# A change to a kernel

A Trainium2 kernel in raw Bass. Each change is traced through the code before it is run; then its result is given, and at the end why.

## The inputs

From the reference program:

~~~python
D_MODEL = 1024
BATCH = 1
SEQ = 512
DEPTH = 2
DEC_BATCH = 8
DEC_SEQ = 16
PAST_LEN = 512
CHUNK = 64
Q_BLOCK = 128
MIX_DIM = D_MODEL
D_FF = 2816
FFN_RES = 0.5
EPS = 1e-6
MLA_HEADS = 8
MLA_NOPE = 64
MLA_ROPE = 32
MLA_V = 64
MLA_Q_LORA = 256
MLA_KV_LORA = 128
ROPE_THETA = 10000.0
MLA_SCALE = (MLA_NOPE + MLA_ROPE) ** -0.5
ML_HEADS = 4
ML_DK = 64
ML_DV = 64
ML_CONV = 4
HG_HEADS = 4
HG_DK = 64
HG_DV = 64
SPLIT_SIZES = (MLA_Q_LORA, MLA_KV_LORA, MLA_ROPE,
               2 * ML_HEADS * ML_DK, ML_HEADS * ML_DV, ML_HEADS * ML_DV, ML_HEADS, ML_HEADS,
               HG_HEADS * HG_DK, HG_HEADS * HG_DK, HG_HEADS * HG_DV, HG_HEADS * HG_DV)
IN_DIM = sum(SPLIT_SIZES)
kernel_name = 'hybrid_stream_mla_mlstm_hgrn2_step'
~~~

The reference program's inputs, by name, type and shape:

~~~text
x_prompt: float32 [1, 512, 1024]
x_sample: float32 [8, 16, 1024]
cache_ckv: float32 [2, 8, 512, 128]
cache_kpe: float32 [2, 8, 512, 32]
state_mlstm_c: float32 [2, 8, 4, 64, 64]
state_mlstm_n: float32 [2, 8, 4, 64]
state_mlstm_m: float32 [2, 8, 4]
state_mlstm_conv: float32 [2, 8, 3, 512]
state_hgrn: float32 [2, 8, 4, 64, 64]
ln_gains: float32 [2, 6, 1024]
w_ffn_in: float32 [2, 2, 1024, 5632]
w_ffn_out: float32 [2, 2, 2816, 1024]
w_in: float32 [2, 1024, 2472]
w_out: float32 [2, 1024, 1024]
mla_q_norm: float32 [2, 256]
mla_kv_norm: float32 [2, 128]
mla_w_uq: float32 [2, 256, 768]
mla_w_uk: float32 [2, 128, 8, 64]
mla_w_uv: float32 [2, 128, 8, 64]
ml_conv_w: float32 [2, 4, 512]
ml_conv_b: float32 [2, 512]
ml_gate_bias: float32 [2, 2, 4]
hg_lb_raw: float32 [2, 256]
hg_norm: float32 [2, 64]
~~~

## The kernel

This version passes the check below. Parts that the changes do not touch are left out, as marked.

~~~python
from contextlib import ExitStack
import numpy as np
import concourse.bass as bass
from concourse import mybir
F32 = mybir.dt.float32
F32R = mybir.dt.float32r
U8 = mybir.dt.uint8
ACT = mybir.ActivationFunctionType
ALU = mybir.AluOpType
AX_X = mybir.AxisListType.X
P = 128
LAYERS, D, DFF = 2, 1024, 2816
TP, NSEQ, TS = 512, 8, 16
T = TP + NSEQ * TS
HALF = T // 2
KD = D // P
# ... lines 17 to 31 left out
PART_AT = [sum(PARTS[:p]) + p * DOWN for p in range(len(PARTS))]
# ... lines 33 to 47 left out
    return DEEP - 1 if n == WOUT + OUT_UNITS - 1 else n % 2
LOADED_BY = [buffer_of(n) for n in range(UNITS)]
LOADS = [LOADED_BY.count(b) for b in range(DEEP)]
LOAD_INC = 64
C_CQ, C_CKV, C_KPE, C_QK, C_V, C_O, C_I, C_F = 0, 256, 384, 416, 928, 1184, 1440, 1444
C_HQ, C_HF, C_HI, C_HG = 1448, 1704, 1960, 2216
PRE_ADD, POST_ADD = KD - 1, 11
SWEPT = KD // 2
QUARTERS = KD // 2
BLK = QUARTERS * P
PRODUCTS = ((0, True), (2, True), (1, False), (0, False), (1, False), (3, True), (2, False))
LASTP = len(PRODUCTS) - 1
GROUPS = (slice(0, 1), slice(1, 3), slice(3, 5), slice(5, 6), slice(6, 7))
# ... lines 61 to 66 left out
XC_SUM, XC_LO4 = (0, 1, 4, 5), 2 * QUARTERS
SQ_PRE = {0: 0, 1: 20, 2: 40}
SQ_POST = {0: 8, 1: 28, 2: 48}
EVICT_AT = {0: 0, 1: 4, 2: 6}
HALF_AT = {0: 0, 1: 4, 2: 6}
FIRST_LAST = {0: FFN_UNITS - 1, 1: FFN1 - 1, 2: UNITS - 1}
# ... lines 73 to 79 stand in the diff
G_LN, G_Q, G_KV, G_CW, G_CB, G_END = 0, 48, 50, 51, 67, 71
NB_COLS = G_END - G_Q
LEVELS = (64, 32, 16, 8, 4, 2, 1)
NLEV = len(LEVELS) + 1
# ... lines 84 to 118 left out
    def __init__(self, sem, per_layer, credit=0):
        self.sem, self.per_layer, self.credit = sem, per_layer, credit
    def nth(self, l, k):
        return self.sem, l * self.per_layer + (k + 1 + self.credit)
class Step:
    def __init__(self, event, k):
        self.event, self.sem, self.k = event, event.sem, k
    def nth(self, l, k):
        return self.event.nth(l, self.k + k)
class Chain:
    def __init__(self, eng, sem):
        self.eng, self.sem, self.n = eng, sem, 0
# ... lines 131 to 134 left out
def encoder(nc, A, O):
# ... lines 136 to 139 left out
    def sem(name):
        return ctx.enter_context(nc.semaphore(name))
# ... lines 142 to 144 left out
    def event(name, per_layer, credit=0):
        return Event(sem(name), per_layer, credit)
    X = tile(ctx, "x", [P, KD, T])
    Y = tile(ctx, "y", [P, KD, T])
# ... lines 149 to 183 left out
    GB = tile(ctx, "gb", [P, 2, T])
    UB = tile(ctx, "ub", [P, 2, T])
    R = tile(ctx, "r", [P, T])
    IDENT = tile(ctx, "ident", [P, P])
    ONES = tile(ctx, "ones", [P, P])
# ... lines 189 to 195 left out
    PS = ctx.enter_context(nc.psum_tensor("ps", [P, 8, 512], F32))
    SY, SX = UB[:, 0, :], UB[:, 1, :]
# ... lines 198 to 296 left out
    ROPET, SWAP, PAIR, KPT = UB[NOPE:P, 0, :], UB[0:QK, 1, 0:P], UB[NOPE:P, 1, P:P + ROPE], GB
# ... lines 298 to 313 left out
    y45 = Y[:, 4:6, :].rearrange("p c t -> p (c t)")
# ... lines 315 to 319 left out
    BC, KK = HF, Y[:, 6:8, :]
    ZA, ZL, ZE = Y[:, 0:2, :], Y[:, 2:4, :], Y[:, 4:6, :]
    loaded = [sem(f"loaded{b}") for b in range(DEEP)]
    hi_ready = sem("hi_ready")
    lo_ready = sem("lo_ready")
    unit_done = sem("unit_done")
    drained = sem("drained")
    setup_in = sem("setup_in")
    xio_ps, xio_sb = sem("xio_ps"), sem("xio_sb")
    unit_half, y_half = event("unit_half", 10), event("y_half", 10)
    sq_ready = event("sq_ready", 60)
    sq_added = event("sq_added", 3 * POST_ADD, 1)
    pre_added = event("pre_added", 3 * PRE_ADD)
    ms_ready = event("ms_ready", 9)
    r_ready = event("r_ready", 9)
    x_ready = event("x_ready", 3 * NPC)
    xh_ready = event("xh_ready", 3 * NPC + KD)
    xl_ready = event("xl_ready", 3 * NPC + KD)
# ... lines 338 to 343 left out
    n_x = 2 * QUARTERS + 1
# ... lines 345 to 385 left out
        event(n, TILES) for n in ("nb_ps", "mk_ps", "wexp_sb", "wt_sb", "kw_sb"))
# ... lines 387 to 398 left out
        event(n, TILES) for n in ("kdt_sb", "ho_ps", "hsq_sb", "hrs_sb", "hr_sb", "oo_sb"))
    hup_ps, st_sb = event("hup_ps", 1), event("st_sb", PT_ + 1)
    x_in, xt_act, gained = sem("x_in"), sem("xt_act"), sem("gained")
# ... lines 402 to 414 left out
        b = LOADED_BY[n]
        return loaded[b], (l * LOADS[b] + LOADED_BY[:n + 1].count(b) + i) * LOAD_INC
    def gain(l, g):
        at = l * G_Q + g if g < G_Q else LAYERS * G_Q + l * NB_COLS + g - G_Q
        return PAR[:, at:at + 1]
    def added(stage, k, h):
        return POST_ADD * stage + k + 1 + (3 * h if k >= SWEPT else 0)
    def squared(stage, k, h):
        return SQ_POST[stage] + k + (SWEPT * h if k >= SWEPT else 0)
    def final(l, stage):
        return stage == 2 and l == LAYERS - 1
    def strassen(f, p, q):
        return (f * (len(PARTS) - 1) + p - 1) * HMAX + q
# ... lines 428 to 444 left out
    N1, N2 = slice(0, HALF), slice(HALF, T)
    T123 = [Y[:, 4 + 2 * e:6 + 2 * e, :].rearrange("p c t -> p (c t)")[:, 0:3 * HALF].rearrange("p (n t) -> p n t", n=3)
            for e in range(2)]
    def held(eng):
        eng.sem_inc(passed, 1)
    def blocks_of(tile_, w):
        for h in range(MH):
            yield h, slice(64 * (h % 2), 64 * (h % 2) + 64), h // 2, w * (h % 2)
# ... lines 453 to 463 left out
    def _(sp):
        def load(u, b, pieces, hold=False, behind=2):
            sp.wait_ge(lo_ready, u - behind + 3)
# ... lines 467 to 508 left out
        def mixers(l):
# ... lines 510 to 512 left out
            sp.wait_ge(unit_done, unit(l, PROJ, 0, 9) + 3)
# ... lines 514 to 557 left out
        for dst, src in (
            (PROW[0:96, 0, :], A["ln_gains"].rearrange("l j (c f) -> (l j c) f", f=P)),
            (HROW[:, :], A["hg_norm"].rearrange("l (a v) -> a (l v)", a=1)),
            (ONES[:, :], A["c_ones"]),
# ... lines 562 to 584 left out
    def _(pe):
# ... lines 586 to 595 left out
        def begin(u):
            pe.wait_ge(lo_ready, u + 3)
            pe.wait_ge(drained, u + 1)
        def wide_unit(l, u, j, split_at):
            begin(u)
            for k in range(KD):
                if split_at is not None:
                    pe.wait_ge(*xl_ready.nth(l, split_at + k))
                for part in range(2):
                    mm = halves(j, 4 * j + 2 * part, k, KD, part, XH, XL)
# ... lines 606 to 614 stand in the diff
                    .then_inc(ms_ready.sem, 1)
        def swept_down(l, stage, base, n):
            first = DOWN - SWEPT
            for h in range(2):
                cut = slice(h * HALF, (h + 1) * HALF)
                for i in range(SWEPT):
                    u = unit(l, base, 0, first + i)
                    wh, wl = down_w(first + i, n)
                    if h == 0:
                        pe.wait_ge(lo_ready, u + 3)
# ... lines 625 to 631 left out
                    mm.then_inc(unit_done if h else unit_half.sem, 1)
        def swept_out(l):
            for h in range(2):
                cut = slice(h * HALF, (h + 1) * HALF)
                for j in range(2):
                    if h == 0:
                        begin(unit(l, WOUT, 1, j))
                    for k in range(KD):
                        for part in range(2):
                            col = slice(part * P, (part + 1) * P)
                            mm = three(PS[:, 4 * j + 2 * h + part, 0:HALF], WH[:, j, k, col], WL[:, j, k, col],
                                       XH[:, k, cut], XL[:, k, cut], k == 0, k == KD - 1)
                        if h and j == 0 and k in (2, 3):
                            sum_squares_y(l, 1, 0, k - 2)
                    mm.then_inc(unit_done if h else unit_half.sem, 1)
        def last_down(l, u, n):
            wh, wl = down_w(DOWN - 1, n)
            begin(u)
            for h in range(2):
                cut = slice(h * HALF, (h + 1) * HALF)
# ... lines 652 to 654 left out
                mm.then_inc(unit_done if h else unit_half.sem, 1)
            finish(l, u)
        def finish(l, u):
# ... lines 658 to 661 left out
                mm.then_inc(xio_ps, 1)
            pe.wait_ge(drained, u + 2)
            for t in range(TILES):
                if t >= 2:
                    pe.wait_ge(*((xt_act, KD // 2 + t // 2) if t % 2 else (xio_sb, KD // 2 + t // 2)))
                turned(END_X[t], t, X)
                if t == 2:
                    pe.wait_ge(*sq_added.nth(l, POST_ADD * 2 + KD - 2))
                    pe.wait_ge(*sq_ready.nth(l, SQ_POST[2] + KD))
                    for n in range(TILES):
                        cut = slice(n * P, (n + 1) * P)
                        for k, squares in enumerate((SY, GB[:, 0, :], GB[:, 1, :])):
                            mm = pe.matmul(PS[:, 2, n:n + 1], squares[:, cut], ONES[:, 0:1], start=k == 0, stop=k == 2)
                    mm.then_inc(ms_ready.sem, 1)
            pe.wait_ge(gained, KD)
            for t in range(TILES):
                if t == 0:
                    pe.wait_ge(drained, u + 3)
                elif t == 1:
                    pe.wait_ge(xt_act, KD // 2 + 2)
# ... lines 682 to 686 left out
        def sum_squares_x(l, pre):
            pe.wait_ge(*pre_added.nth(l, PRE_ADD * pre + PRE_ADD - 1))
            for n in range(4):
                mm = pe.matmul(PS[:, n, HALF:HALF + T // 4], ONES[:, :], SX[:, n * (T // 4):(n + 1) * (T // 4)],
# ... lines 691 to 696 left out
        def first_pair(l, base, pre, behind):
            def piece(j, n):
                c, cut = PIECES[n]
                for part in range(2):
                    col = slice(part * P, (part + 1) * P)
                    for h in range(2):
                        if cut == slice(0, T) or cut.start == h * HALF:
# ... lines 704 to 709 left out
            for n in range(LEAD):
                pe.wait_ge(*xl_ready.nth(l, SPLIT_PRE[pre] + n))
# ... lines 712 to 718 left out
            for n in range(LEAD, NPC):
                pe.wait_ge(*xl_ready.nth(l, SPLIT_PRE[pre] + n))
                mm = piece(0, n)
                if n == NPC - 1:
                    mm.then_inc(unit_done, 1)
                    sum_squares_x(l, pre)
                    piece(1, n - 1)
                if n != NPC - 2:
                    mm = piece(1, n)
            mm.then_inc(unit_done, 1)
        def product_x(s, k):
# ... lines 730 to 732 left out
            c, cut = {0: (k, N1), 3: (QUARTERS + k, N1), 5: (k, N2), 6: (QUARTERS + k, N2)}[s]
            return XH[:, c, cut], XL[:, c, cut]
        def strassen_unit(l, u, j, g):
            pe.wait_ge(drained, u + 1)
            for s, (bank, fresh) in enumerate(PRODUCTS):
# ... lines 738 to 747 left out
                if s == 5:
                    pe.wait_ge(lo_ready, u + 3)
# ... lines 750 to 755 left out
                mm.then_inc(unit_done if s == LASTP else pd_ps.sem, 1)
        def down(l, base, n, h_from, stage=None):
# ... lines 758 to 771 left out
            for i in range(2):
                chunk(i, n - 1).then_inc(unit_done, 1)
            ends = stage is not None and final(l, stage)
            for i in range(2, DOWN if stage is None else DOWN - 1 if ends else DOWN - SWEPT):
# ... lines 776 to 778 left out
                mm.then_inc(unit_done, 1)
# ... lines 780 to 798 left out
        def proj(l):
# ... lines 800 to 804 left out
            for i in range(2):
                for j in range(2):
# ... lines 807 to 821 left out
                    mm.then_inc(unit_done, 1)
# ... lines 823 to 1242 left out
        pe.sem_inc(unit_done, CREDIT)
# ... lines 1244 to 1246 left out
        for c in range(KD):
            if c >= 3:
                pe.wait_ge(xt_act if c % 2 == 0 else xio_sb, (c - 3) // 2 + 1)
            if c == 5:
# ... lines 1251 to 1253 left out
                pe.matmul(PS[:, 6, 256:256 + LAYERS * DK], ONES[0:1, :], HROW[:, :], start=True, stop=True)\
# ... lines 1255 to 1261 left out
        pe.wait_ge(xt_act, KD // 2)
# ... lines 1263 to 1284 left out
    ENDS_P, ENDS_S = slice(P - 1, TP, P), slice(TP + TS - 1, T, TS)
    TB = GB
    @block.scalar
    def _(act):
        chain = Chain(act, act_chain)
        def run(out, in_, func, **kw):
            return nc.scalar.activation(out, in_, func, **kw)
        def logarithms():
            nc.scalar.preload_act_table_set("natural_log_exp_and_others")
        def split_hi(l, base, i, j):
            act.wait_ge(*arrived(l, base + j, i))
            act.wait_ge(unit_done, unit(l, base, i, j) + 1)
            run(WH[:, j % 2, :, :], RAWK[:, j % 2, :, :], ACT.Copy).then_inc(hi_ready, 1)
        def split_first_hi(l, base, j, freed):
            act.wait_ge(*arrived(l, base + j))
            act.wait_ge(*freed)
            run(NH[:, j, :, :], RAWK[:, j, :, :], ACT.Copy).then_inc(hi_ready, 1)
        def split_third_hi(l, base):
            u = unit(l, base, 0, 2)
            act.wait_ge(*arrived(l, base + 2))
            act.wait_ge(unit_done, u - 3 + 3)
            run(WH[:, 0, :, :], RAWK[:, 0, :, :], ACT.Copy).then_inc(hi_ready, 1)
        def split_last_out_hi(l):
            act.wait_ge(*arrived(l, WOUT + 3))
            act.wait_ge(unit_done, unit(l, WOUT, 0, 1) + 3)
            run(WH[:, 1, :, :], WRAW3, ACT.Copy).then_inc(hi_ready, 1)
        def stores_done(l):
            act.wait_ge(ml_stored, (l + 1) * 256)
            act.wait_ge(stored, (l + 1) * (16 * LAYER_STORES))
        def inverse_rms_x(l, pre):
            act.wait_ge(*ms_ready.nth(l, 3 * pre))
# ... lines 1316 to 1323 left out
            run(r, r, ACT.Exp, scale=-0.5).then_inc(r_ready.sem, 1)
        def square_last(l, h, u):
            if h:
                act.wait_ge(drained, u + 3)
            else:
                act.wait_ge(*y_half.nth(l, EVICT_AT[2]))
                act.wait_ge(*sq_added.nth(l, POST_ADD * 2 + KD - 2))
            cut = slice(h * HALF, (h + 1) * HALF)
            run(GB[:, 1, cut], Y[:, KD - 1, cut], ACT.Square).then_inc(sq_ready.sem, 1)
        def square_half(l, stage, k, h, evicted):
            act.wait_ge(*evicted)
            act.wait_ge(*sq_added.nth(l, added(stage, k - 2, h)))
            cut = slice(h * HALF, (h + 1) * HALF)
            run(GB[:, k % 2, cut], Y[:, k, cut], ACT.Square).then_inc(sq_ready.sem, 1)
        def norm_ffn(l, stage, u, to, nl, nb):
            def first_half(k):
                square_half(l, stage, k, 0, y_half.nth(l, EVICT_AT[stage] + k - SWEPT))
            split_first_hi(nl, nb, 0, (unit_done, u - 5 + 3))
# ... lines 1342 to 1344 left out
            split_first_hi(nl, nb, 1, (unit_done, u - 5 + 3))
            first_half(7)
            inverse_rms_y(l, stage, 0)
            high_of_x(*to, (l, stage), 0)
            square_half(l, stage, 4, 1, (drained, u - 3 + 3))
            high_of_x(*to, (l, stage), 1)
            square_half(l, stage, 5, 1, (drained, u - 2 + 3))
            high_of_x(*to, (l, stage), 2)
            square_half(l, stage, 6, 1, (drained, u - 1 + 3))
            high_of_x(*to, (l, stage), 3)
            square_half(l, stage, 7, 1, (drained, u + 3))
            high_of_x(*to, (l, stage), 4)
            inverse_rms_y(l, stage, 1)
            for n in range(HALVED, NPC):
                high_of_x(*to, (l, stage), n)
        def norm_out(l, to, nl, nb):
# ... lines 1361 to 1380 stand in the diff
        def finish(l, u):
            def gain_of_y(c):
                run(YG[:, c, :], Y[:, c, :], ACT.Copy, scale=gain(l, 40 + c)).then_inc(gained, 1)
            def tile_of_x(t):
                act.wait_ge(xio_ps, KD + t + 2)
                run(XIO[:, t, :], PS[:, END_X[t]:END_X[t] + 2, :].rearrange("p b n -> p (b n)"), ACT.Copy)\
                    .then_inc(xt_act, 1)
# ... lines 1388 to 1393 left out
            act.wait_ge(*ms_ready.nth(l, 7))
            chain.link(run(RT, PS[:, 2, 0:TILES], ACT.Ln, scale=1.0 / D))
            run(RT, RT, ACT.Exp, scale=-0.5).then_inc(r_ready.sem, 1)
            tile_of_x(3)
        def square_y(l, k, u, stage):
            act.wait_ge(drained, u + 3)
            act.wait_ge(*sq_added.nth(l, POST_ADD * stage + k - 1))
            run(GB[:, k % 2, :], Y[:, k, :], ACT.Square).then_inc(sq_ready.sem, 1)
        def silu(l, j, h, done):
            act.wait_ge(*done)
            run(GB[:, j, :], GB[:, j, :], ACT.Silu).then_inc(silu_ready.sem, 1)
        def high_h(l, j, k, done):
            act.wait_ge(*done)
# ... lines 1407 to 1411 left out
        def group_hi(l, at, q, g, n):
# ... lines 1413 to 1417 left out
            if q == 0:
                act.wait_ge(unit_done, unit(l, at, 0, 0) + FIRST_FREED[n] - 5)
            elif n == G_S4:
                act.wait_ge(unit_done, unit(l, at, 0, q - 1) + 3)
# ... lines 1422 to 1424 left out
        def seed_y(l, stage, f):
# ... lines 1426 to 1428 left out
            run(SY, SY, ACT.Copy, scale=EPS * D / P).then_inc(sq_added.sem, 1)
        def strassen_up(l, f, p, base):
            at, n = base + PART_AT[p], PARTS[p]
            h0 = f * HT + sum(PARTS[:p])
            def gate_2(q):
                act.wait_ge(*gate_ready.nth(l, h0 + q))
                run(GB[:, q % 2, N2], GB[:, q % 2, N2], ACT.Silu).then_inc(silu_ready.sem, 1)
            for q in range(n):
# ... lines 1437 to 1451 left out
                run(GB[:, j, N2], b, ACT.Copy).then_inc(pc_sb.sem, 1)
# ... lines 1453 to 1459 left out
                run(GB[:, j, N1], GB[:, j, N1], ACT.Silu)
# ... lines 1461 to 1469 left out
        def plain_up(l, f, base):
            n, h0 = PARTS[0], f * HT
            for k in range(n):
# ... lines 1473 to 1475 left out
                if k == 3:
                    for i in range(DEEP):
                        split_hi_d(l, base + n, i, n, (unit_done, u + 2 + i // 2))
                silu(l, k % 2, h0 + k, gate_ready.nth(l, h0 + k))
                high_h(l, k % 2, k, (drained, u + 3) if k else h_ready.nth(l, h_at(f)))
                if k:
                    for c in (2 * k - 2, 2 * k - 1)[0:2] if k < 3 else ():
# ... lines 1483 to 1488 stand in the diff
            act.wait_ge(unit_done, unit(l, base, 1, 1) + 3)
            run(XH[:, 0:QUARTERS, N2], T4[:, :, :], ACT.Copy).then_inc(xc_act.sem, 1)
        def down(l, base, n, stage=None, after=None):
            for k in range(DOWN if stage is None else DOWN - 1 if final(l, stage) else DOWN - SWEPT):
                u = unit(l, base, 0, k)
                if k < DOWN - DEEP:
                    split_hi_d(l, base, k + DEEP, n, (unit_done, u + 3))
# ... lines 1496 to 1499 left out
        def ffn(l, f, base):
# ... lines 1501 to 1522 left out
                norm_ffn(l, 0, last, (l, 1), l, PROJ)
            elif l + 1 < LAYERS:
                norm_ffn(l, 2, last, (l + 1, 0), l + 1, FFN0)
# ... lines 1526 to 1534 stand in the diff
                act.wait_ge(*x_ready.nth(residual[0], NPC * residual[1] + n))
            run(XH[:, c, cut], X[:, c, cut], ACT.Copy, scale=gain(l, 16 * pre + c)).then_inc(xh_ready.sem, 1)
            if cut.stop == T:
                square_x(l, c, pre)
        def proj(l):
            for n in range(PROJ_UNITS):
# ... lines 1541 to 1546 left out
                if n == 2:
# ... lines 1548 to 1550 left out
                    run(ZA, ZA, ACT.Ln, bias=ONES[:, 0:1]).then_inc(zl_sb.sem, 1)
                if n == 6:
                    act.wait_ge(*xl_ready.nth(l, SPLIT_PRE[1] + NPC - 1))
                    act.wait_ge(drained, unit(l, PROJ, 0, 5) + 3)
                    act.wait_ge(*rt_ps.nth(l, 0))
                    run(GB[:, :, :], CQ[:, :, :], ACT.Square)
                    run(R[:, :], CKVT[:, :], ACT.Square).then_inc(mla_sq.sem, 1)
# ... lines 1558 to 1560 left out
                if n >= 8:
                    act.wait_ge(*mla_ms.nth(l, n - 8))
                    r = GB[:, n - 8, :]
# ... lines 1564 to 1571 left out
                if n == 4:
                    act.wait_ge(*zd_sb.nth(l, 0))
                    chain.link(run(ZE, ZE, ACT.Exp, scale=-1.0))
                    run(ZE, ZE, ACT.Ln, bias=ONES[:, 0:1]).then_inc(ze_sb.sem, 1)
        def mla(l):
# ... lines 1577 to 1606 left out
            def pair_output(pair):
                act.wait_ge(*ot_ps.nth(l, pair))
                run(Y[:, pair, 0:TP], PS[:, 2, :], ACT.Copy).then_inc(o_sb.sem, 1)
            def gates_in():
                act.wait_ge(stored, l * (16 * LAYER_STORES) + 16 * 4)
                run(R[0:MH, :], MISC[32:32 + MH, :], ACT.Identity, bias=GBIAS[32:36, l:l + 1])
                run(GB[0:MH, 0, :], MISC[0:MH, :], ACT.Identity, bias=GBIAS[0:4, l:l + 1]).then_inc(ga_sb.sem, 1)
            def gates_log():
                act.wait_ge(*gab_sb.nth(l, 0))
                chain.link(run(GB[0:MH, 1, :], GB[0:MH, 1, :], ACT.Exp, scale=-1.0))
                run(GB[0:MH, 1, :], GB[0:MH, 1, :], ACT.Ln, bias=ONES[0:MH, 0:1]).then_inc(gl_sb.sem, 1)
# ... lines 1618 to 1650 left out
            run(Y[0:24, 3, 0:512], PS[0:24, 1, :], ACT.Copy).then_inc(cn_sb.sem, 1)
# ... lines 1652 to 1739 left out
            run(Y[:, 0:4, TP:T], PS[:, 3, :].rearrange("p (c t) -> p c t", t=P), ACT.Copy).then_inc(mla_done.sem, 1)
# ... lines 1741 to 1744 left out
        def recurrent(l):
# ... lines 1746 to 1757 left out
            def inverse_rms(t):
                act.wait_ge(*ho_ps.nth(l, t))
                run(OSQ[:, :, :].rearrange("p h v -> p (h v)"), HOUT, ACT.Square).then_inc(hsq_sb.sem, 1)
# ... lines 1761 to 1763 left out
            def outputs(t):
                act.wait_ge(*ot2_ps.nth(l, t))
                run(Y[:, 4:8, t * P:(t + 1) * P], PS[:, 7, :].rearrange("p (c t) -> p c t", t=P),
# ... lines 1767 to 1796 left out
        def high_of_y(l, c):
            run(XH[:, c, :], Y[:, c, :], ACT.Copy).then_inc(xh_ready.sem, 1)
        def wout(l):
# ... lines 1800 to 1803 left out
            for n in range(2):
                split_hi(l, WOUT, 0, n + 1)
                if n:
                    split_last_out_hi(l)
                act.wait_ge(drained, unit(l, WOUT, 0, n) + 3)
                for c in range(2):
                    act.wait_ge(*sq_added.nth(l, POST_ADD + 2 * n + c - 1))
                    run(GB[:, c, :], Y[:, 2 * n + c, :], ACT.Square).then_inc(sq_ready.sem, 1)
            norm_out(l, (l, 2), l, FFN1)
        logarithms()
        def x_in_place(c):
            act.wait_ge(xio_ps, c + (1 if c < 5 else 2))
            run(X[:, c, :], psf[:, (c % 3) * 1024:(c % 3) * 1024 + T], ACT.Copy).then_inc(xt_act, 1)
        x_in_place(1)
        x_in_place(3)
        split_first_hi(0, FFN0, 0, (unit_done, CREDIT))
        x_in_place(5)
        act.wait_ge(dve_setup, 4)
        for n in range(NPC):
            if n == 2:
                x_in_place(7)
            if n == 4:
# ... lines 1826 to 1831 stand in the diff
        act.wait_ge(act_setup, 1)
        run(LB[:, 2:4, :], LB[:, 2:4, :], ACT.Ln, bias=ONES[:, 0:1]).then_inc(act_setup, 1)
        act.wait_ge(dve_setup, 8)
# ... lines 1835 to 1845 left out
    def _(dve):
        chain = Chain(dve, dve_chain)
        V = nc.vector
        def split_lo(l, base, i, j):
            dve.wait_ge(hi_ready, unit(l, base, i, j) + 1)
            j = j % 2
            V.tensor_tensor(WL[:, j, :, :], RAWK[:, j, :, :], WH[:, j, :, :].bitcast(F32), ALU.subtract)\
                .then_inc(lo_ready, 1)
        def split_first_lo(l, base, j):
            dve.wait_ge(hi_ready, unit(l, base, 0, j) + 1)
            V.tensor_tensor(NL[:, j, :, :], RAWK[:, j, :, :], NH[:, j, :, :].bitcast(F32), ALU.subtract)\
                .then_inc(lo_ready, 1)
        def split_last_out_lo(l):
            dve.wait_ge(hi_ready, unit(l, WOUT, 0, 3) + 1)
            V.tensor_tensor(WL[:, 1, :, :], WRAW3, WH[:, 1, :, :].bitcast(F32), ALU.subtract).then_inc(lo_ready, 1)
        def split_lo_d(l, base, k, n):
            dve.wait_ge(hi_ready, unit(l, base, 0, k) + 1)
            hi, lo = down_w(k, n)
            V.tensor_tensor(lo, down_raw(k, n), hi.bitcast(F32), ALU.subtract).then_inc(lo_ready, 1)
        def group_lo(l, at, q, g, n):
# ... lines 1866 to 1870 left out
            V.tensor_tensor(lo, group_raw(n, q % 2), hi.bitcast(F32), ALU.subtract)\
                .then_inc(lo_ready if n == G_A22 else pl_sb.sem, 1)
        def block_sum(l, at, q, g, n):
# ... lines 1874 to 1885 left out
            out, in0, in1, op = {S1: (s1, a21, a22, ALU.add), S3: (a21, a11, a21, ALU.subtract),
                                 S2: (s2, s1, a11, ALU.subtract), S4_: (S4[:, :], a12, s2, ALU.subtract)}[n]
            V.tensor_tensor(out, in0, in1, op).then_inc(ss_sb.sem, 1)
        def gated(l, j, h):
            dve.wait_ge(*silu_ready.nth(l, h))
            V.tensor_tensor(UB[:, j, :], GB[:, j, :], UB[:, j, :], ALU.mult).then_inc(h_ready.sem, 1)
        def strassen_up(l, f, p, base):
            at, n = base + PART_AT[p], PARTS[p]
            h0 = f * HT + sum(PARTS[:p])
            def gate_2(q):
                j, u = q % 2, unit(l, at, 0, q)
                dve.wait_ge(unit_done, u + 3)
                V.tensor_tensor(GB[:, j, N2], PS[:, 4 * j + 2, 0:HALF], GB[:, j, N2], ALU.add).then_inc(drained, 1)
            def gate_2_r(q):
                j, u = q % 2, unit(l, at, 0, q)
                dve.wait_ge(drained, u + 3)
                V.tensor_tensor(GB[:, j, N2], GB[:, j, N2], R[:, N2], ALU.mult).then_inc(gate_ready.sem, 1)
            for q in range(n):
# ... lines 1904 to 1925 left out
                V.tensor_tensor(GB[:, j, N1], a, R[:, N1], ALU.mult).then_inc(pu_sb.sem, 1)
                dve.wait_ge(*pc_sb.nth(l, 3 * g + COPY_U3))
                V.tensor_tensor(UB[:, j, N2], c, UB[:, j, N1], ALU.add).then_inc(pu_sb.sem, 1)
                dve.wait_ge(*pd_ps.nth(l, LASTP * g + 5))
                V.tensor_tensor(UB[:, j, N1], d, UB[:, j, N1], ALU.add).then_inc(pu_sb.sem, 1)
# ... lines 1931 to 1949 left out
        def combined_lo(l, f, c):
            dve.wait_ge(*xc_act.nth(l, f * n_x + QUARTERS + c))
            V.tensor_tensor(TC[:, 1, :, c, :], T123[c % 2], TC[:, 0, :, c, :].bitcast(F32), ALU.subtract)\
                .then_inc(xc_dve.sem, 1)
        def fourth_lo(l, f):
            dve.wait_ge(*xc_act.nth(l, f * n_x + 2 * QUARTERS))
            V.tensor_tensor(XL[:, 0:QUARTERS, N2], T4[:, :, :], XH[:, 0:QUARTERS, N2].bitcast(F32), ALU.subtract)\
                .then_inc(xc_dve.sem, 1)
        def plain_up(l, f, base):
            n, h0 = PARTS[0], f * HT
            for k in range(n):
# ... lines 1961 to 1968 left out
                dve.wait_ge(unit_done, u + 3)
# ... lines 1970 to 1983 left out
                V.tensor_tensor(*up, two(GB[:, j, :]), ALU.mult).then_inc(drained, 1)
# ... lines 1985 to 1989 left out
        def down(l, base, n, add, stage=None, after=None):
            def evicted(k):
                dve.wait_ge(unit_done, unit(l, base, 0, k) + 3)
                y, ps = two(Y[:, k, :]), PS[:, 4 * (k % 2):4 * (k % 2) + 2, 0:HALF]
                ins = V.tensor_tensor(y, ps, y, ALU.add) if add else V.tensor_copy(y, ps)
                ins.then_inc(drained, 1)
            for k in range(DOWN if stage is None else DOWN - 1 if final(l, stage) else DOWN - SWEPT):
# ... lines 1997 to 2001 left out
        def last_half(l, h):
            if h:
                dve.wait_ge(unit_done, unit(l, UNITS - 1, 0, 0) + 3)
            else:
                dve.wait_ge(*unit_half.nth(l, HALF_AT[2]))
            y = Y[:, KD - 1, h * HALF:(h + 1) * HALF]
            V.tensor_tensor(y, PS[:, 4 + h, 0:HALF], y, ALU.add).then_inc(drained if h else y_half.sem, 1)
        def swept_down(l, stage, k, h):
            if h:
                dve.wait_ge(unit_done, unit(l, FIRST_LAST[stage], 0, 0) - (KD - 1 - k) + 3)
            else:
                dve.wait_ge(*unit_half.nth(l, HALF_AT[stage] + k - SWEPT))
            y = Y[:, k, h * HALF:(h + 1) * HALF]
            V.tensor_tensor(y, PS[:, 2 * (k - SWEPT) + h, 0:HALF], y, ALU.add).then_inc(drained if h else y_half.sem, 1)
        def swept_out(l, j, h):
            if h:
                dve.wait_ge(unit_done, unit(l, WOUT, 1, j) + 3)
            else:
                dve.wait_ge(*unit_half.nth(l, HALF_AT[1] + j))
            V.tensor_copy(Y[:, SWEPT + 2 * j:SWEPT + 2 * j + 2, h * HALF:(h + 1) * HALF],
                          PS[:, 4 * j + 2 * h:4 * j + 2 * h + 2, 0:HALF]).then_inc(drained if h else y_half.sem, 1)
        def ffn(l, f, base):
            split_lo(l, base, 0, 2)
            plain_up(l, f, base)
            for p, n in enumerate(PARTS):
# ... lines 2027 to 2029 left out
                if p + 1 < len(PARTS):
                    def first_products(k):
                        to = (l, base + PART_AT[p + 1], 0, strassen(f, p + 1, 0))
                        if k == FIRST_FREED[0]:
                            if p == 0:
                                fourth_lo(l, f)
                            for n_sum in (S1, S3, S2, S4_):
                                block_sum(*to, n_sum)
                        for s, freed in enumerate(FIRST_FREED):
                            if freed == k:
                                group_lo(*to, s)
# ... lines 2041 to 2043 left out
        def lo_of_x(l, pre, n):
            c, cut = PIECES[n]
            dve.wait_ge(*xh_ready.nth(l, SPLIT_PRE[pre] + n))
# ... lines 2047 to 2057 stand in the diff
                dve.wait_ge(*r_ready.nth(l, 3 * stage + (1 if n == 0 else 2)))
            chain.link(V.scalar_tensor_tensor(out=Y[:, c, cut], in0=Y[:, c, cut],
                                              scalar=gain(l, 16 * stage + 8 + c),
                                              in1=R[:, cut], op0=ALU.mult, op1=ALU.mult))
            V.tensor_tensor(X[:, c, cut], X[:, c, cut], Y[:, c, cut], ALU.add).then_inc(x_ready.sem, 1)
        def residual_end(l, stage, to):
            for n in range(HALVED, NPC):
                residual_piece(l, stage, n)
                if n > HALVED:
                    lo_of_x(*to, n - 1)
            lo_of_x(*to, NPC - 1)
        def residual_ffn(l, stage, to, nl, nb):
            split_first_lo(nl, nb, 0)
            for k in range(SWEPT, KD):
                swept_down(l, stage, k, 0)
            split_first_lo(nl, nb, 1)
# ... lines 2074 to 2076 left out
            lo_of_x(*to, 0)
            swept_down(l, stage, 5, 1)
            residual_piece(l, stage, 2)
            lo_of_x(*to, 1)
            swept_down(l, stage, 6, 1)
            residual_piece(l, stage, 3)
            lo_of_x(*to, 2)
            swept_down(l, stage, 7, 1)
            residual_piece(l, stage, 4)
            lo_of_x(*to, 3)
            lo_of_x(*to, 4)
            residual_end(l, stage, to)
# ... lines 2089 to 2106 stand in the diff
        def finish(l):
            last_half(l, 0)
            last_half(l, 1)
            for t in range(0, TILES, 2):
# ... lines 2111 to 2115 left out
            for t in range(TILES):
                dve.wait_ge(xio_ps, KD + TILES + t + 2)
                if t % 2:
                    dve.wait_ge(xt_act, KD // 2 + t // 2 + 1)
                V.scalar_tensor_tensor(out=XIO[:, t, :],
                                       in0=PS[:, END_Y[t]:END_Y[t] + 2, :].rearrange("p b n -> p (b n)"),
                                       scalar=RT[:, t:t + 1], in1=XIO[:, t, :], op0=ALU.mult, op1=ALU.add)\
# ... lines 2123 to 2134 left out
        def hgrn_difference(l):
            dve.wait_ge(*zs_sb.nth(l, 0))
            for g in range(2):
                ins = V.tensor_scalar(ZL[:, g, :], ZL[:, g, :], HB[:, l, 2 + g:3 + g], None, ALU.add)
# ... lines 2139 to 2146 left out
        def hgrn_sums(l):
            dve.wait_ge(*ze_sb.nth(l, 0))
            chain.link(V.tensor_tensor(ZA, ZL, ZE, ALU.add))
            for g in range(2):
                for at in (*range(0, TP, P), *range(TP, T, TS)):
                    w = P if at < TP else TS
                    ins = V.tensor_tensor_scan(HF[:, g, at:at + w], ONES[:, 0:w], ZA[:, g, at:at + w], 0.0,
                                               ALU.mult, ALU.add)
            ins.then_inc(bc_sb.sem, 1)
        def output_gate(l):
            dve.wait_ge(*oexp_sb.nth(l, 0))
            chain.link(V.tensor_scalar(OG[:, :, :], OG[:, :, :], 1.0, None, ALU.add))
            chain.link(V.reciprocal(OG[:, :, :], OG[:, :, :]))
        def rotated_keys(l):
            R_, S_ = slice(NOPE, QK), slice(QK, P)
# ... lines 2162 to 2167 left out
            for h in range(2):
                cut = slice(h * HALF, (h + 1) * HALF)
                ins = V.tensor_tensor(MISC[R_, cut], PS[S_, 3 + 4 * h, 0:HALF], UB[S_, 0, cut], ALU.mult)
            chain.link(ins)
            V.tensor_tensor(KPER[S_, :], KPER[R_, :], MISC[R_, :], ALU.add)
            chain.link(V.tensor_tensor(KPER[R_, :], KPER[R_, :], MISC[R_, :], ALU.add))
            dve.sem_inc(kpe_ready.sem, 1)
        def scaled_latents(l):
# ... lines 2176 to 2180 left out
            V.scalar_tensor_tensor(out=CKVT[:, :], in0=CKVT[:, :], scalar=gain(l, G_KV),
                                   in1=GB[:, 1, :], op0=ALU.mult, op1=ALU.mult).then_inc(cq_ready.sem, 1)
        gate_steps = {8: output_gate, 1: hgrn_abs, 2: hgrn_log_sigmoids, 3: hgrn_difference, 5: hgrn_sums}
        def proj(l):
            for n in range(PROJ_UNITS):
# ... lines 2186 to 2196 left out
                dve.wait_ge(unit_done, unit(l, PROJ, 0, n) + 3)
# ... lines 2198 to 2230 left out
        def mla(l):
# ... lines 2232 to 2248 left out
            def normalise(n):
# ... lines 2250 to 2254 left out
                V.tensor_scalar(Y[:, h // 2, at:at + 64], out, MX[:, n % 4, 3:4], None, ALU.mult).then_inc(on_sb.sem, 1)
# ... lines 2256 to 2424 left out
        def recurrent(l):
# ... lines 2426 to 2501 left out
            V.tensor_tensor(WL[:, 0, :, :], WRAW, WH[:, 0, :, :].bitcast(F32), ALU.subtract).then_inc(lo_ready, 1)
# ... lines 2503 to 2517 left out
        def wout(l):
# ... lines 2519 to 2528 left out
            for n in range(2):
                split_lo(l, WOUT, 0, n + 1)
                dve.wait_ge(unit_done, unit(l, WOUT, 0, n) + 3)
# ... lines 2532 to 2536 left out
        dve.sem_inc(lo_ready, CREDIT)
        dve.sem_inc(drained, CREDIT)
# ... lines 2539 to 2543 left out
        def x_in_place(c):
            dve.wait_ge(xio_ps, c + (1 if c < 5 else 2))
            V.tensor_copy(X[:, c, :], psf[:, (c % 3) * 1024:(c % 3) * 1024 + T]).then_inc(xio_sb, 1)
# ... lines 2547 to 2559 left out
        split_first_lo(0, FFN0, 0)
        dve.wait_ge(dve_setup, 4)
        for n in range(NPC):
            if n == 4:
                split_first_lo(0, FFN0, 1)
# ... lines 2565 to 2574 left out
        V.scalar_tensor_tensor(out=HB[:, 1, 0:4].rearrange("p (a b) -> p a b", b=2), in0=LB[:, 0:2, :], scalar=0.0,
                               in1=LB[:, 2:4, :], op0=ALU.min, op1=ALU.subtract).then_inc(dve_setup, 1)
# ... lines 2577 to 2591 left out
    def _(pool):
# ... lines 2593 to 2603 left out
        def sum_y(l, stage):
            if stage == 1:
                pool.wait_ge(*sq_ready.nth(l, SQ_POST[stage]))
                held(pool)
                G.memset(SY, 0.0).then_inc(sq_added.sem, 1)
            def add(k, cut, done, squares):
                pool.wait_ge(*sq_added.nth(l, POST_ADD * stage + done))
                pool.wait_ge(*sq_ready.nth(l, squares))
                held(pool)
                G.tensor_tensor(SY[:, cut], SY[:, cut], GB[:, k % 2, cut], ALU.add).then_inc(sq_added.sem, 1)
            if final(l, stage):
                for k in range(KD - 2):
                    add(k, slice(0, T), k, SQ_POST[stage] + k)
                return
            for k in range(SWEPT):
# ... lines 2619 to 2625 stand in the diff
        def store(dst, src):
            held(pool)
            pool.dma_start(dst, src).then_inc(stored, 16)
        def mla(l):
            pool.wait_ge(unit_done, unit(l, PROJ, 0, 1) + 3)
# ... lines 2631 to 2655 left out
            pool.wait_ge(unit_done, unit(l, PROJ, 0, 9) + 3)
# ... lines 2657 to 2674 left out
            pool.dma_start(O["p_conv"][l, 0], Y[0:3, 2, 0:512]).then_inc(cn_stored, 16)
            pool.dma_start(O["s_conv"][l].rearrange("b r n -> (b r) n"), Y[0:24, 3, 0:512]).then_inc(cn_stored, 16)
# ... lines 2677 to 2692 left out
            store(O["p_m"][l, 0].rearrange("(h a) -> h a", a=1), GB[0:MH, 0, TP - 1:TP])
            store(O["s_m"][l].rearrange("b (h a) -> h b a", a=1), GB[0:MH, 0, ENDS_S].unsqueeze(2))
# ... lines 2695 to 2762 left out
        pool.sem_inc(hl_ready.sem, CREDIT)
        pool.sem_inc(sq_added.sem, 1)
# ... lines 2765 to 2799 left out
~~~

## The check

Each version is built for the chip and then run in the instruction-level simulator with its race detector on. The run must end, and the outputs must be finite and agree with the reference within bounds. A version can fail by a data race, a semaphore race, a deadlock, NaN or inf, wrong values, a read of memory that it has not written, or a refusal by the build. The simulator fills memory that was never written with NaN and refuses most reads of bytes that still belong to an earlier tile.

## Change 1, to the kernel above

~~~diff
--- before.py
+++ after.py
@@ -73,7 +73,7 @@
 HALVED = 5
 PIECES = [(c, slice(h * (T // 2), (h + 1) * (T // 2))) for h in range(2) for c in range(HALVED)] + \
     [(c, slice(0, T)) for c in range(HALVED, KD)]
-NPC = len(PIECES)
+NPC, LATE = len(PIECES), 2
 LEAD = HALVED - 2
 SPLIT_PRE = {0: 0, 1: NPC, 2: 2 * NPC + KD}
 SPLIT_MIX = 2 * NPC
@@ -606,9 +606,13 @@
             mm.then_inc(unit_done, 1)
         def sum_squares_y(l, stage, h, n):
             cut = slice(h * HALF, (h + 1) * HALF)
+            three_terms = stage == 1 and h == 1
             if n == 0:
-                pe.wait_ge(*sq_added.nth(l, added(stage, KD - 2, h)))
+                pe.wait_ge(*sq_added.nth(l, added(stage, KD - 3 if three_terms else KD - 2, h)))
                 pe.matmul(PS[:, h, 0:HALF], ONES[:, :], SY[:, cut], start=True, stop=False)
+                if three_terms:
+                    pe.wait_ge(*sq_ready.nth(l, squared(stage, KD - 2, h)))
+                    pe.matmul(PS[:, h, 0:HALF], ONES[:, :], GB[:, 0, cut], start=False, stop=False)
             else:
                 pe.wait_ge(*sq_ready.nth(l, squared(stage, KD - 1, h)))
                 pe.matmul(PS[:, h, 0:HALF], ONES[:, :], GB[:, 1, cut], start=False, stop=True)\
@@ -1361,20 +1365,20 @@
             u = unit(l, WOUT, 1, 1)
             for k in range(SWEPT, KD):
                 square_half(l, 1, k, 0, y_half.nth(l, EVICT_AT[1] + k // 2 - 2))
+            act.wait_ge(lo_ready, u + 3)
+            stores_done(l)
+            split_first_hi(nl, nb, 0, (unit_done, u - 2 + 3))
             inverse_rms_y(l, 1, 0)
             for n in range(2):
                 high_of_x(*to, (l, 1), n)
-            act.wait_ge(lo_ready, u + 3)
-            stores_done(l)
-            split_first_hi(nl, nb, 0, (unit_done, u - 2 + 3))
+            split_first_hi(nl, nb, 1, (unit_done, u - 2 + 3))
             high_of_x(*to, (l, 1), 2)
             for k in (4, 5):
                 square_half(l, 1, k, 1, (drained, u - 1 + 3))
-            split_first_hi(nl, nb, 1, (unit_done, u - 2 + 3))
             high_of_x(*to, (l, 1), 3)
-            high_of_x(*to, (l, 1), 4)
             for k in (6, 7):
                 square_half(l, 1, k, 1, (drained, u + 3))
+            high_of_x(*to, (l, 1), 4)
             inverse_rms_y(l, 1, 1)
             for n in range(HALVED, NPC):
                 high_of_x(*to, (l, 1), n)
@@ -1483,6 +1487,7 @@
                         act.wait_ge(*xc_dve.nth(l, f * n_x + XC_SUM[c]))
                         run(TC[:, 0, :, c, :], T123[c % 2], ACT.Copy).then_inc(xc_act.sem, 1)
         def g_of_x(l, f):
+            act.wait_ge(*pre_added.nth(l, PRE_ADD * 2 * f + QUARTERS - 2))
             for c in range(QUARTERS):
                 run(Y[:, c, :], X[:, c, :], ACT.Copy, scale=gain(l, 32 * f + c)).then_inc(xc_act.sem, 1)
         def fourth_hi(l, f, base):
@@ -1526,9 +1531,7 @@
             else:
                 finish(l, last)
         def square_x(l, c, pre):
-            if c >= 3:
-                act.wait_ge(*pre_added.nth(l, PRE_ADD * pre + c - 3))
-            run(GB[:, c % 2, :] if c else SX, X[:, c, :], ACT.Square).then_inc(sq_ready.sem, 1)
+            run(Y[:, c, :] if c else SX, X[:, c, :], ACT.Square).then_inc(sq_ready.sem, 1)
         def high_of_x(l, pre, residual, n):
             c, cut = PIECES[n]
             if residual is not None:
@@ -1826,6 +1829,8 @@
                 split_first_hi(0, FFN0, 1, (unit_done, CREDIT))
             if PIECES[n][0] % 2 == 0:
                 act.wait_ge(xio_sb, PIECES[n][0] // 2 + 1)
+            else:
+                act.wait_ge(xt_act, PIECES[n][0] // 2 + 1)
             high_of_x(0, 0, None, n)
         act.wait_ge(dve_setup, 7)
         run(LB[:, 2:4, :], LB[:, 2:4, :], ACT.Exp, scale=-1.0).then_inc(act_setup, 1)
@@ -2047,11 +2052,16 @@
             V.scalar_tensor_tensor(out=XL[:, c, cut], in0=X[:, c, cut], scalar=gain(l, 16 * pre + c),
                                    in1=XH[:, c, cut].bitcast(F32), op0=ALU.mult, op1=ALU.subtract)\
                 .then_inc(xl_ready.sem, 1)
-            if cut.stop == T and c:
-                dve.wait_ge(*sq_ready.nth(l, SQ_PRE[pre] + c))
-                if c >= 2:
-                    dve.wait_ge(*pre_added.nth(l, PRE_ADD * pre + c - 2))
-                V.tensor_tensor(SX, SX, GB[:, c % 2, :], ALU.add).then_inc(pre_added.sem, 1)
+            if cut.stop == T and c > LATE:
+                square_added(l, pre, c - LATE)
+            if n == NPC - 1:
+                for c in range(KD - LATE, KD):
+                    square_added(l, pre, c)
+        def square_added(l, pre, c):
+            dve.wait_ge(*sq_ready.nth(l, SQ_PRE[pre] + c))
+            if c >= 2:
+                dve.wait_ge(*pre_added.nth(l, PRE_ADD * pre + c - 2))
+            V.tensor_tensor(SX, SX, Y[:, c, :], ALU.add).then_inc(pre_added.sem, 1)
         def residual_piece(l, stage, n):
             c, cut = PIECES[n]
             if n in (0, HALVED):
@@ -2089,18 +2099,18 @@
         def residual_out(l, to, nl, nb):
             for j in range(2):
                 swept_out(l, j, 0)
+            split_first_lo(nl, nb, 0)
             residual_piece(l, 1, 0)
             residual_piece(l, 1, 1)
             lo_of_x(*to, 0)
             residual_piece(l, 1, 2)
             lo_of_x(*to, 1)
             swept_out(l, 0, 1)
-            split_first_lo(nl, nb, 0)
+            split_first_lo(nl, nb, 1)
             lo_of_x(*to, 2)
             residual_piece(l, 1, 3)
+            swept_out(l, 1, 1)
             residual_piece(l, 1, 4)
-            swept_out(l, 1, 1)
-            split_first_lo(nl, nb, 1)
             lo_of_x(*to, 3)
             lo_of_x(*to, 4)
             residual_end(l, 1, to)
@@ -2619,7 +2629,10 @@
                 add(k, slice(0, T), k, squared(stage, k, 0))
             for h in range(2):
                 for k in range(SWEPT, KD - 1):
-                    add(k, slice(h * HALF, (h + 1) * HALF), k + 3 * h, squared(stage, k, h))
+                    if stage == 1 and h == 1 and k == KD - 2:
+                        pool.sem_inc(sq_added.sem, 1)
+                    else:
+                        add(k, slice(h * HALF, (h + 1) * HALF), k + 3 * h, squared(stage, k, h))
         def load(s, dst, src):
             held(pool)
             pool.dma_start(dst, src).then_inc(s, 16)
~~~

### Trace

**Step 1. Hunks.**
1. `NPC, LATE = len(PIECES), 2`: a new constant; NPC stays 13.
2. `sum_squares_y`: for stage 1, h 1, PE waits for one Pool add fewer and adds a matmul reading `GB[:, 0, cut]` into `PS[:, 1, 0:HALF]`. Semaphores `sq_added`, `sq_ready`.
3. `norm_out` (ACT): both `split_first_hi` calls move earlier, `high_of_x` 4 moves later. NH, RAWK, `hi_ready`.
4. `g_of_x`: a new wait on `pre_added` before writing `Y[:, 0:4, :]`.
5. `square_x`: squares for c >= 1 go to `Y[:, c, :]` instead of GB; a wait is removed.
6. Startup: a wait on `xt_act` for odd chunks.
7. `lo_of_x` and `square_added` (DVE): adds into SX run LATE chunks later and read Y.
8. `residual_out` (DVE): `split_first_lo` calls and `swept_out(l, 1, 1)` move.
9. `sum_y` (Pool): the stage 1, h 1, k 6 add becomes `pool.sem_inc(sq_added.sem, 1)`.

**Step 2. Are all seven pre adds made, in order (hunks 1, 7)?** PIECES 0 to 4 are c 0..4 in the first half, 5 to 9 the second half, 10 to 12 the full chunks 5..7. With `cut.stop == T and c > LATE`: n=8 (c=3) adds 1; n=9 adds 2; n=10 adds 3; n=11 adds 4; n=12 adds 5, then the loop adds 6 and 7. That is seven, equal to PRE_ADD = KD - 1. For c=7 the wait is `pre_added` index 5, value 6 in the first use, the add of c=6. The sequence is sound.

**Step 3. Does ACT overwrite Y while it is needed (hunk 5)?** `square_x(c)` follows `x_ready` for a piece ending at T. `residual_piece` increments `x_ready` on its last instruction, which reads `Y[:, c, cut]`; the first-half piece of that chunk was counted earlier by the same engine. So both halves are consumed. DVE reads the square only after `sq_ready` index SQ_PRE + c, which counts c+1 squares; SX from c=0 is covered too. ACT no longer waits for DVE here, so no cycle is added. At startup there is no residual; whether any setup tile shares Y is in left-out lines.

**Step 4. Who writes Y next (hunk 4)?** `g_of_x` writes chunks 0..3. Its wait is `PRE_ADD * 2 * f + QUARTERS - 2`: index 2 for f=0, 16 for f=1, hence the third add of pre 0 or pre 2, c=3. Chunk 0 held no square. That closes on the new wait. T123 in chunks 4..7 is written in unprinted lines, so it cannot be traced.

**Step 5. Startup (hunk 6).** `x_in_place` on ACT runs 1, 3, 5, then 7 at n=2, so `xt_act` reaches 4. Chunk c asks for `c // 2 + 1`: 1, 2, 3, 4 for c 1, 3, 5, 7. Chunk 7 is first needed at n=12. No hang.

**Step 6. Do ACT and DVE block each other in the new order (hunks 3, 8)?** ACT: squares 4..7 h0, hi 0, rms 0, high 0 and 1, hi 1, high 2, squares 4, 5 h1, high 3, squares 6, 7 h1, high 4. DVE: two h0 evictions, lo-split 0, pieces 0 and 1, lo 0, piece 2, lo 1, `swept_out(0,1)`, lo-split 1, lo 2, piece 3, `swept_out(1,1)`, piece 4, lo 3, lo 4. Lo-split 0 needs hi 0, behind h0 squares and the earlier `lo_ready` and stores. Lo-split 1 needs hi 1, which follows high 0 and 1, whose pieces precede. Squares 4, 5 need `drained` of the first eviction, already past; squares 6, 7 need the second, now before piece 4. No cycle among printed waits. NH and NL's aliases are left out; hi keeps `lo_ready`, `stores_done` and `u - 2 + 3` ahead of both.

**Step 7. The counts behind the third term (hunks 2, 9).** Stage 1 has 11 increments: memset index 11; k 0..3 indices 12..15; h0 k 4..6 indices 16..18; h1 k=4 index 19, k=5 index 20, then the bare increment, index 21. `added(1, 5, 1)` = 11 + 6 + 3 = 20. With the credit of 1, the PE wait for layer 0 is `sq_added` >= 22. Totals agree. `squared(1, 6, 1)` = 28 + 6 + 4 = 38, the square of k=6 h1: correct. The new operand is F32 in SBUF, and start=False, stop=False lies between the start and stop matmuls of the group, so the arithmetic is legal.

**Step 8. Is value 22 reached only when the k=5 add has finished?** Pool's instructions for k=5 and k=6 at h=1 are:
- k=5: waits index 19 (value 21) and the square, then `G.tensor_tensor(SY[:, cut], SY[:, cut], GB[:, k % 2, cut], ALU.add).then_inc(sq_added.sem, 1)`, incrementing on completion.
- k=6: `pool.sem_inc(sq_added.sem, 1)`, with no wait before it.

At k=5's start the semaphore holds 21. The add would raise it to 22 at completion. The bare increment is next and is not attached to an engine instruction. The Trainium skill's PSUM page says that an increment on a sequencer-only instruction can fire once earlier instructions are dispatched, before they complete. So 21 to 22 can come from the bare increment while the add is still running.

Does any earlier wait fence it? The removed `add(6, ...)` carried `pool.wait_ge(*sq_added.nth(l, POST_ADD * stage + done))` with done = 9, index 20: exactly the fence for k=5's add. It went with the block. Elsewhere, `dve.sem_inc(kpe_ready.sem, 1)` follows a `chain.link`, whose body is not printed, so nothing rests on it.

**Step 9. Who is misled?** PE waits for 22, then reads `SY[:, cut]`: it could read a sum without k=5. ACT's `square_half(l, 1, 7, 1, ...)` waits `added(1, 5, 1)`, also 22, then overwrites `GB[:, 1, N2]`, the bytes the k=5 add reads. Both waits can be met by either of two increments. Actual lateness depends on timing, since square 7 follows square 6 on ACT, but no line orders the increment after the add.

**Step 10. Weighing.** Every count, index and order traced elsewhere closes on a printed line, aliases and the T123 writers aside. The fault is at `pool.sem_inc(sq_added.sem, 1)`: the increment is unordered against the completion of the preceding add, and waits for 22 accept either. The semaphore ambiguity exists on every schedule; stale SY or overwritten GB is only its possible consequence. The forecast is a semaphore race, with a pass possible if the simulator treats that increment as in order behind Pool's work.

Verdict before the run: it fails with a semaphore race (chance of passing: 27 in 100).

### Result

The version failed with a semaphore race.

~~~text
SemaphoreRace: PE (I-6373) waits for semaphore $114 sq_added >= 22, which can be met by Pool (I-26193) (incremented it to 21), Pool (I-26197) (incremented it to 22) and also by Pool (I-26193) (incremented it to 21), Pool (I-26198) (incremented it to 23): on hardware the wait may pass after either.
~~~

## Trying a fix

Step 8 found this fault. I-26193 is the k=4 add reaching 21, I-26197 the k=5 add counted as 22, and I-26198 the bare increment counted as 23. PE I-6373 wants 22, which I-26198 can supply early. The repair puts back the removed fence on index 20.

~~~diff
--- before.py
+++ after.py
@@ -2631,4 +2631,5 @@
                 for k in range(SWEPT, KD - 1):
                     if stage == 1 and h == 1 and k == KD - 2:
+                        pool.wait_ge(*sq_added.nth(l, POST_ADD * stage + k + 3 * h))
                         pool.sem_inc(sq_added.sem, 1)
                     else:
~~~

The wait resolves to 11 + 6 + 3 = 20, value 22 in layer 0, so the bare increment to 23 comes after the k=5 add completes; PE and the square of k=7 can then be met by one order only. Pool waits only for its own earlier add, so no cycle appears, and the total stays 11 in stage 1. The remaining risk is a second race, around the squares now kept in Y or the next seed of SY in left-out lines. Chance of passing: 77 in 100.

The patched version passed the check.

The pass confirms that ordering the bare increment after the k = 5 add removes the race, and shows no second fault behind it. It does not prove each other hunk alone, and the patched version was not run on a chip. The patch cures the fault: the increment now stays behind the add it could overtake. The saved k = 6 add stays saved; what is given up is only that Pool could go on past the k = 5 add before it completed.

## Why change 1 failed

The deciding rule, which the Trainium skill's PSUM page gives, is that a sequencer-only increment can fire once earlier instructions are dispatched. So a chip is exposed too: PE could read `SY[:, cut]` before the k = 5 square is in it (not run). In the passing kernel the k = 6 trip was itself an `add`, whose wait with done = 9 held its increment behind the k = 5 add.

The trace in hindsight. The forecast was right, by the real cause. Step 8 decided it: it found the bare increment without a wait and the fence lost with the removed `add`. Its values 21 and 22 recount correctly, as do step 7's indices 11 to 21.

A phrase in step 3 is false: "the first-half piece of that chunk was counted earlier" holds for chunks 0 to 4, while 5 to 7 are single full-width pieces. Its conclusion stands.

Step 9's overwrite of `GB[:, 1, N2]` springs from the same increment, and the wait in the patched version closes it as well. Steps 3, 4 and 6 left setup aliases of Y, the T123 writers and the NH and NL aliases open on left-out lines. The patched version keeps those parts, and the check raised nothing there.

To carry over. When a change replaces an instruction that carried its own wait with a bare semaphore increment to keep a count, check whether the increment can run before the preceding engine instruction's own increment, and which waits name that earlier value.
